# A change to a kernel

A Trainium2 kernel in raw Bass for eight cores. Each change is traced through the code before it is run; then its result is given, and at the end why.

## The inputs

From the reference program:

~~~python
D_MODEL = 2048
BATCH = 4
SEQ = 4096
DEPTH = 1
N_ATTN_HEADS = 8
HEAD_DIM = 128
ATTN_WIDTH = N_ATTN_HEADS * HEAD_DIM
POOL_WINDOWS = (2, 4, 8, 16)
N_POOL_GROUPS = len(POOL_WINDOWS)
POOL_GROUP_WIDTH = 256
POOL_WIDTH = N_POOL_GROUPS * POOL_GROUP_WIDTH
N_BRANCHES = 2
IN_WIDTH = 3 * ATTN_WIDTH + POOL_WIDTH + N_BRANCHES * D_MODEL
D_FF = 5632
CONV_WIDTH = 3
PLE_DIM = 256
Q_BLOCK = 128
EPS = 1e-6
kernel_name = "hybrid_stickbreak_pool_convffn_layer"
def setup_inputs(seed: int = 0) -> dict:
    key = jax.random.key(seed)
    ks = jax.random.split(key, 20)
    f32 = jnp.float32
    def w(k, shape, fan_in):
        return jax.random.normal(k, shape, f32) * (fan_in ** -0.5)
    def gain(k, shape):
        return 1.0 + 0.02 * jax.random.normal(k, shape, f32)
    return {
        "x": jax.random.normal(ks[0], (BATCH, SEQ, D_MODEL), f32),
        "p": jax.random.normal(ks[1], (DEPTH, BATCH, SEQ, PLE_DIM), f32),
        "norm_mix_pre": gain(ks[2], (DEPTH, D_MODEL)),
        "w_in": w(ks[3], (DEPTH, D_MODEL, IN_WIDTH), D_MODEL),
        "w_attn_branch": w(ks[4], (DEPTH, ATTN_WIDTH, D_MODEL), ATTN_WIDTH),
        "w_pool_group": w(ks[5], (DEPTH, N_POOL_GROUPS, POOL_GROUP_WIDTH, POOL_GROUP_WIDTH), POOL_GROUP_WIDTH),
        "pool_scale": gain(ks[6], (DEPTH, POOL_WIDTH)),
        "w_pool_branch": w(ks[7], (DEPTH, POOL_WIDTH, D_MODEL), POOL_WIDTH),
        "w_out": w(ks[8], (DEPTH, D_MODEL, D_MODEL), D_MODEL),
        "norm_mix_post": gain(ks[9], (DEPTH, D_MODEL)),
        "norm_ffn_pre": gain(ks[10], (DEPTH, D_MODEL)),
        "w_up": w(ks[11], (DEPTH, D_MODEL, 2 * D_FF), D_MODEL),
        "conv_w": w(ks[12], (DEPTH, CONV_WIDTH, 2 * D_FF), CONV_WIDTH),
        "conv_b": 0.01 * jax.random.normal(ks[13], (DEPTH, 2 * D_FF), f32),
        "w_down": w(ks[14], (DEPTH, D_FF, D_MODEL), D_FF),
        "norm_ffn_post": gain(ks[15], (DEPTH, D_MODEL)),
        "w_ple": w(ks[16], (DEPTH, PLE_DIM, D_MODEL), PLE_DIM),
        "w_ple_gate": w(ks[17], (DEPTH, D_MODEL, D_MODEL), D_MODEL),
        "norm_ple_post": gain(ks[18], (DEPTH, D_MODEL)),
    }
~~~

## The kernel

This version passes the check below. Parts that the changes do not touch are left out, as marked.

~~~python
import numpy as np
import contextlib
import concourse.bass as bass
import concourse.mybir as mybir
from concourse.bass_utils import run_bass_kernel_spmd
F32 = mybir.dt.float32
BF16 = mybir.dt.bfloat16
U8 = mybir.dt.uint8
AF = mybir.ActivationFunctionType
ALU = mybir.AluOpType
D = 2048
NH = 8
# ... lines 13 to 17 left out
SLOT = 4096
NSLOT = 4
NKV = 6
# ... lines 21 to 24 left out
KB = 1024
# ... lines 26 to 29 left out
WEIGHTS = {
# ... lines 31 to 41 left out
CHUNKS = {name: chunks_of(name) for name in WEIGHTS}
# ... lines 43 to 58 left out
    def mark(self, *key, by=1):
        self.n += by
        self.value[key] = self.n
        return by
    def at(self, *key):
        return self.value.get(key, 1) if self.h is None else self.value[key]
class Idle:
    def then_inc(self, h, n):
        return self
    def wait_ge(self, h, v):
        return None
# ... lines 70 to 77 left out
    def v(self, a=0, b=None):
        return self.ap[:, a:self.n if b is None else b]
def units_of(t):
    return [(h, c, b, 128 * b if c == 2 * t + 1 else 0)
            for h in range(NH) for c in range(2 * t + 1, -1, -1) for b in (3, 2, 1, 0)]
# ... lines 83 to 102 left out
    for key, w in keys:
# ... lines 104 to 118 left out
    for key, n in keys:
# ... lines 120 to 122 left out
def steps_in_kv():
# ... lines 124 to 126 left out
    late = [(("k", 7, h), 2) for h in range(5, 8)] + [(("v", 7, jj, cg), 2) for cg in range(2) for jj in range(4)]
# ... lines 128 to 131 left out
def build_program():
    nc = bass.Bass("TRN2", target_bir_lowering=False)
    dt_in = lambda name, shape: nc.dram_tensor(name, shape, F32, kind="ExternalInput").ap()
    internal = lambda name, shape, dt: nc.dram_tensor(name, shape, dt, kind="Internal").ap()
# ... lines 136 to 143 left out
    gains = dt_in("gains", [5, D])
# ... lines 145 to 152 left out
    scr = {name: internal("ws_" + name, [len(CHUNKS[name]), 128, SLOT], BF16) for name in WEIGHTS if name not in "kv"}
    for name in extra:
        scr[name] = internal("es_" + name, [128, extra[name]], BF16)
    scr["pT"] = internal("es_pT", [4, 128, 1024], BF16)
    with contextlib.ExitStack() as es:
        SBT = es.enter_context(nc.sbuf_tensor("SB", [128, SB_BYTES], U8))
        PS = es.enter_context(nc.psum_tensor("PS", [128, 8 * 512], F32))
# ... lines 160 to 167 left out
        gbc = alloc(D, F32)
# ... lines 169 to 182 left out
        def at(lo, nelem, dt):
            assert lo + nelem * (4 if dt == F32 else 2) <= SB_BYTES, lo
            return Buf(SBT, lo, nelem, dt)
# ... lines 186 to 197 left out
        r_y = base + 64 * KB
        r_a = r_y + 44 * KB
        xr = [at(r_xr, D, F32), at(r_xr + 8 * KB, D, F32), at(r_a + 28 * KB, D, F32)]
# ... lines 201 to 205 left out
        tcg = [at(r_y + i * 2 * KB, 512, F32) for i in range(6)]
        tcv = [at(r_y + (12 + i * 2) * KB, 512, F32) for i in range(6)]
        sga = [at(r_y + i * 2 * KB, 512, F32) for i in range(5)]
        sgb = [at(r_y + (10 + i * 2) * KB, 512, F32) for i in range(5)]
        tt = [at(r_y + (20 + i * 2) * KB, 512, F32) for i in range(5)]
        mh = at(r_y + 20 * KB, 7 * 512, BF16)
# ... lines 212 to 218 stand in the diff
        pgT = at(r_a + 16 * KB, 8 * 512, BF16)
        yh = at(r_a + 16 * KB, D, F32)
        wpg = at(r_a + 24 * KB, 2048, BF16)
        xns = [at(r_a + 24 * KB, D, BF16), at(r_a + 28 * KB, D, BF16)]
        pmat = at(r_a + 36 * KB, PM_N * 128, BF16)
        gbc2 = at(r_a + 36 * KB, D, F32)
        actT = at(r_a, NFC * 512, BF16)
        x2T = at(r_a, 16 * 512, BF16)
        wple = at(r_a + 16 * KB, 4096, BF16)
        pT = at(r_a + 24 * KB, 1024, BF16)
# ... lines 229 to 231 left out
        def sig(name):
            s = Sig(name)
            sigs.append(s)
            return s
        c_mats, c_cols, c_masks, mh_in = sig("mats_in"), sig("cols_in"), sig("masks_in"), sig("halo_masks_in")
        wk_in = [sig("wk_in%d" % i) for i in range(4)]
        wv_in = [sig("wv_in%d" % i) for i in range(4)]
        wq_in = [sig("wq_in%d" % i) for i in range(4)]
        ht_out, ht_in, hth_in = sig("ht_out"), sig("ht_in"), sig("hth_in")
        kept = [sig("kept%d" % i) for i in range(NSLOT)]
# ... lines 242 to 248 stand in the diff
        k_out, v_out = sig("k_out"), sig("v_out")
        pmat_in, wpg_in = sig("pmat_in"), sig("wpg_in")
        p_in, wple_in = sig("p_in"), sig("wple_in")
        x1_out = [sig("x1_out%d" % j) for j in range(4)]
        x2_out = [sig("x2_out%d" % j) for j in range(4)]
        y_out = [sig("y_out%d" % j) for j in range(4)]
        tr_pe, mm_pe, z_pe, cum_pe, av_pe = sig("tr_pe"), sig("mm_pe"), sig("z_pe"), sig("cum_pe"), sig("av_pe")
        sq_act, rstd_act, tr_act, ev_act = sig("sq_act"), sig("rstd_act"), sig("tr_act"), sig("ev_act")
        e_act, l_act, a_act, ln_act = sig("e_act"), sig("l_act"), sig("a_act"), sig("ln_act")
        tap_act, gelu_act, copy_act = sig("tap_act"), sig("gelu_act"), sig("copy_act")
        ms_dve, norm_dve, tr_dve, ev_dve = sig("ms_dve"), sig("norm_dve"), sig("tr_dve"), sig("ev_dve")
        sum_dve, o_dve, conv_dve, act_dve = sig("sum_dve"), sig("o_dve"), sig("conv_dve"), sig("act_dve")
        res_dve, red_dve, mul_dve, edge_dve = sig("res_dve"), sig("red_dve"), sig("mul_dve"), sig("edge_dve")
        def bank(b, lo=0, hi=512):
            return PS[:, b * 512 + lo:b * 512 + hi]
        def col(c, n=1):
            return small.v(c, c + n)
        def w3(buf, name, ci):
            nk, cw = CHUNKS[name][ci][1], WEIGHTS[name][5]
            return buf.v(0, nk * cw).rearrange("p (k c) -> p k c", c=cw)
        BANK, EMPTIED, IN_BANK, SLOT_AT, RING = {}, {}, {}, {}, []
        walk = {"first": True, "bank": 0}
        STEPS = {}
# ... lines 272 to 285 stand in the diff
            if walk["first"]:
                SLOT_AT[t, name, ci] = len(RING)
                RING.append((name, ci, last, t))
            r = SLOT_AT[t, name, ci]
            landed = (cast_in if is_cast(name, ci, t) else ring_in)[r % NSLOT]
            pe.wait_ge(landed.h, landed.at(r))
            return w3(ring[r % NSLOT], name, ci)
        def advance(bg, key, half=None):
# ... lines 294 to 595 left out
        def pe_o(pe, t):
            pe.wait_ge(ev_dve.h, ev_dve.at(*(("mixh", 3) if t == 0 else ("mix", t, 15))))
            for cg in range(4):
                last = ("oh", cg) if t == 0 else ("o", t, cg, 3)
                ws = [pe_slot(pe, t, "o", 2 * cg + i, *last) for i in range(2)]
# ... lines 601 to 610 stand in the diff
                advance(bg, ("first", t, j))
                pe_tr(pe, ("f", t), j, xny[j], norm_dve, ("f", t), j)
            if t == 0:
                pe_tr(pe, ("f", t), 4, xnh, norm_dve, ("f", t), 4)
# ... lines 615 to 632 left out
            for cg in range(4):
                for ksi in range(6):
                    ci = cg * 6 + ksi
                    ks, nk, _ = CHUNKS["d"][ci]
                    w = pe_slot(pe, t, "d", ci, "dk", t, cg, ksi, 3)
                    if cg == 0:
# ... lines 639 to 645 stand in the diff
                        ins.then_inc(mm_pe.h, mm_pe.mark("dk", t, cg, ksi, j))
        def pe_ple(pe, t, bg):
            for j in range(4):
                advance(bg, ("fill", t, j))
# ... lines 650 to 655 left out
            for cg in range(4):
                ws = [pe_slot(pe, t, "pgate", 2 * cg + i, "pgate", t, cg, 3) for i in range(2)]
                for j0 in (0, 2):
                    for j in (j0, j0 + 1):
                        b = pe_bank(pe, ("pgate", t, cg, j), ev_act, "pgate", t, cg, j)
                        pe_form_b(pe, b, x2T, 512, j, ws).then_inc(mm_pe.h, mm_pe.mark("pgate", t, cg, j))
# ... lines 662 to 758 left out
        def act_s1_norm(act, t, j, xi, xnb, before):
            tag = ("s1", t)
            act.wait_ge(xr_in[xi].h, xr_in[xi].at(tag, j))
            for s, key in before:
                act.wait_ge(s.h, s.at(*key))
            act.activation(out=xnb.v(), in_=xr[xi].v(), func=AF.Square, accum_out=col(j)).then_inc(
                sq_act.h, sq_act.mark(tag, j))
            act_rstd(act, tag, j, 16 + j, 8 + j)
        def act_q(act, t, i):
# ... lines 768 to 772 left out
            act.activation(out=qo.v(i * 512, (i + 1) * 512), in_=bank(BANK["q", t, i]), func=AF.Copy, scale=QSCALE).then_inc(
                ev_act.h, ev_act.mark("q", t, i))
        def act_kv_load(act, t, g, h, c):
            G = GBASE[t] + g
            if G >= NKV:
                act.wait_ge(av_pe.h, av_pe.at(LAST_UNIT[G - NKV]))
            act.dma_start(out=kvr[G % NKV].v(), in_=KVs[h, c]).then_inc(kvr_in[G % NKV].h, kvr_in[G % NKV].mark(G, by=16))
        LAST_UNIT = {}
        for t_ in (0, "h", 1, 2, 3):
            if t_ == "h":
# ... lines 783 to 798 stand in the diff
                    act.wait_ge(cum_pe.h, cum_pe.at(U))
                    if U >= 3:
                        act.wait_ge(av_pe.h, av_pe.at(U - 3))
                    if i >= 3 and i % 4 == 2 and (i - 3) // 4 + NKV < len(groups):
                        act_kv_load(act, t, (i - 3) // 4 + NKV, *groups[(i - 3) // 4 + NKV])
# ... lines 804 to 819 left out
        def act_halo_attention(act):
            units = HALO_UNITS
            n = len(units)
            for s in range(n + 3):
                if s == 0:
                    act.wait_ge(k_out.h, k_out.at(6))
                    act.wait_ge(v_out.h, v_out.at(6))
# ... lines 827 to 843 left out
        def act_s3(act, t, bg):
# ... lines 845 to 880 left out
            for M in range(4):
                for name, sg, user in (("ga", sga, "ab"), ("gp", sgb, "mix")):
                    for i in range(4):
# ... lines 884 to 886 left out
                        if M:
                            act.wait_ge(ev_dve.h, ev_dve.at(user, t, m - 4))
                        elif t:
                            act.wait_ge(res_dve.h, res_dve.at("p", t - 1, 3))
                        act.activation(out=sg[i].v(), in_=bank(BANK[name, t, m]), func=AF.Sigmoid).then_inc(
                            ev_act.h, ev_act.mark(name, t, m))
                    if t == 0:
                        act.wait_ge(mm_pe.h, mm_pe.at(name + "h", M, 1))
                        if M:
                            act.wait_ge(ev_dve.h, ev_dve.at(user + "h", M - 1))
                        act.activation(out=sg[4].v(), in_=bank(BANK[name + "h", M]), func=AF.Sigmoid).then_inc(
                            ev_act.h, ev_act.mark(name + "h", M))
        def act_sumsq(act, src_sig, skey, piece, c, *mark):
            act.wait_ge(src_sig.h, src_sig.at(*skey))
            act.wait_ge(sq_act.h, sq_act.n)
            act.activation(out=gsq.v(), in_=piece, func=AF.Square, accum_out=col(c)).then_inc(sq_act.h, sq_act.mark(*mark))
        def act_o(act, t):
            tag = ("s1", t + 1)
            for cg in range(4):
                if t < 3:
# ... lines 907 to 910 left out
                    else:
                        before = [(norm_dve, (tag, cg - 2)), (tr_pe, (tag, cg - 2, 1))]
                    act_s1_norm(act, t + 1, cg, cg % 2, xns[cg % 2], before)
# ... lines 914 to 925 stand in the diff
                    act_q(act, t + 1, 2 * j + 1)
                act.wait_ge(res_dve.h, res_dve.at("o", t, j))
                act.activation(out=(xny[j] if j < 4 else xnh).v(), in_=xr[XSLOT[j]].v(), func=AF.Square,
                               accum_out=col(j)).then_inc(sq_act.h, sq_act.mark(("f", t), j))
                act_rstd(act, ("f", t), j, 16 + j, 8 + j)
        def act_ffn(act, t, bg):
            act.wait_ge(res_dve.h, res_dve.at("o", t, 3))
# ... lines 933 to 954 left out
                            gelu_act.h, gelu_act.mark(t, f))
            for cg in range(4):
                for ksi in range(6):
# ... lines 958 to 965 stand in the diff
                advance(bg, ("fill", t, j))
                act.wait_ge(res_dve.h, res_dve.at("d", t, j))
                act.activation(out=xny[j].v(), in_=xr[XSLOT[j]].v(), func=AF.Copy).then_inc(copy_act.h, copy_act.mark(t, j))
# ... lines 969 to 971 left out
            late = []
            for cg in range(4):
                for j0 in (0, 2):
                    for j in (j0, j0 + 1):
                        n = cg * 4 + j
                        act.wait_ge(mm_pe.h, mm_pe.at("pgate", t, cg, j))
                        if n >= 4:
                            act.wait_ge(mul_dve.h, mul_dve.at(t, (n - 4) // 4, j))
                        act.activation(out=sgp[j].v(), in_=bank(BANK["pgate", t, cg, j]), func=AF.Sigmoid).then_inc(
# ... lines 981 to 984 left out
                    late = [(cg, j0), (cg, j0 + 1)]
# ... lines 986 to 998 left out
        XSLOT = (0, 1, 2, 0, 1)
# ... lines 1000 to 1115 left out
        def dve_s3(dve, t, bg):
# ... lines 1117 to 1119 left out
            for cc in range(1, 8, 2):
                advance(bg, ("pl", t, cc - 1))
                dve.wait_ge(mm_pe.h, mm_pe.at("pl", t, cc))
                dve.tensor_copy(plT.v(cc * 512, (cc + 1) * 512), bank(BANK["pl", t, cc])).then_inc(
# ... lines 1124 to 1129 left out
            for M in range(4):
# ... lines 1131 to 1135 left out
                for i in range(4):
                    m = 4 * M + i
                    dve_gated(dve, "pb", "gp", (t, m), (t, m), (t, m), sgb[i], sgb[i], None)
                    dve.wait_ge(ev_dve.h, ev_dve.at("pb", t, m))
                    dve.tensor_tensor(out=mxT.v(m * 512, (m + 1) * 512), in0=sgb[i].v(), in1=tt[i].v(),
                                      op=ALU.add).then_inc(ev_dve.h, ev_dve.mark("mix", t, m))
                if t == 0:
                    dve_gated(dve, "pbh", "gph", (M,), (M,), (M,), sgb[4], sgb[4], None)
                    dve.wait_ge(ev_dve.h, ev_dve.at("pbh", M))
                    dve.tensor_tensor(out=mxTh.v(M * 512, (M + 1) * 512), in0=sgb[4].v(), in1=tt[4].v(),
                                      op=ALU.add).then_inc(ev_dve.h, ev_dve.mark("mixh", M))
        def dve_gated(dve, name, gate, k1, k2, k3, dst, sg, before):
            dve.wait_ge(mm_pe.h, mm_pe.at(name, *k1))
            dve.wait_ge(ev_act.h, ev_act.at(gate, *k2))
            if before:
                dve.wait_ge(ev_dve.h, ev_dve.at(*before))
            dve.tensor_tensor(out=dst.v(), in0=bank(BANK[(name,) + k1]), in1=sg.v(), op=ALU.mult).then_inc(
                ev_dve.h, ev_dve.mark(name, *k3))
        def dve_o(dve, t):
            for cg in range(4):
                if t < 3:
                    dve_s1_norm(dve, t + 1, cg, cg % 2)
                for j in range(4):
# ... lines 1159 to 1178 stand in the diff
                    dve_ms(dve, ("f", t), i, i, 16 + i, 1, sq_act, ("f", t), i)
                    if i == 0:
                        dve.wait_ge(gain2_in.h, gain2_in.at(t))
                    dve_norm(dve, ("f", t), i, xr[XSLOT[i]].v(), 8 + i, xny[i] if i < 4 else xnh, gbc2)
        def dve_sum_res(dve, tag, nb, *last):
            dve.wait_ge(sq_act.h, sq_act.at(*last))
            dve.tensor_reduce(out=col(34, nb), in_=col(40, nb * 4).rearrange("p (j c) -> p j c", c=4),
                              axis=mybir.AxisListType.X, op=ALU.add).then_inc(red_dve.h, red_dve.mark(tag))
            dve_ms(dve, tag, 0, 34, 22, nb, red_dve, tag)
# ... lines 1188 to 1199 stand in the diff
                advance(bg, ("first", t, j))
                dve_tr(dve, ("f", t), j, h2T, 512, j)
            if t == 0:
                dve_tr(dve, ("f", t), 4, h2Th, 128, 0)
            corr4 = corr.v().rearrange("p (s c e) -> p s c e", s=4, e=2)
            wtap = lambda ch, tap: cf.v(CF_CONVW + ch * 3 + tap, CF_CONVW + ch * 3 + tap + 1)
            for Fg in range(22):
                for part in range(2):
                    if t == 0:
# ... lines 1209 to 1211 left out
                        for ml in range(2):
                            ch = part * NFC + 2 * Fg + ml
                            e = bank(BANK["uph", Fg, part], ml * 128, (ml + 1) * 128).rearrange("p (s r) -> p s r", r=32)
                            dve.tensor_scalar(out=corr4[:, :, ch, 1], in0=e[:, :, 31], scalar1=wtap(ch, 0), scalar2=None,
                                              op0=ALU.mult).then_inc(edge_dve.h, edge_dve.mark(Fg, part, ml, 0))
                            if Fg + part + ml:
                                dve.wait_ge(edge_dve.h, edge_dve.n - 1)
                            dve.tensor_scalar(out=tiny.v(0, 4), in0=e[:, :, 30], scalar1=wtap(ch, 0), scalar2=None,
                                              op0=ALU.mult).then_inc(edge_dve.h, edge_dve.mark(Fg, part, ml, 1))
                            dve.wait_ge(edge_dve.h, edge_dve.at(Fg, part, ml, 1))
                            dve.scalar_tensor_tensor(out=corr4[:, :, ch, 0], in0=e[:, :, 31], scalar=wtap(ch, 1),
                                                     in1=tiny.v(0, 4), op0=ALU.mult, op1=ALU.add).then_inc(
                                edge_dve.h, edge_dve.mark(*((Fg, part) if ml else (Fg, part, ml, 2))))
                    for f in (2 * Fg, 2 * Fg + 1):
# ... lines 1226 to 1230 left out
                        dve.scalar_tensor_tensor(out=tcb.v(1, 512), in0=bank(ps, 0, 511), scalar=wtap(ch, 1), in1=tcb.v(1, 512),
                                                 op0=ALU.mult, op1=ALU.add).then_inc(conv_dve.h, conv_dve.mark(t, part, f, 0))
                        dve.wait_ge(conv_dve.h, conv_dve.at(t, part, f, 0))
                        dve.scalar_tensor_tensor(out=tcb.v(2, 512), in0=bank(ps, 0, 510), scalar=wtap(ch, 0), in1=tcb.v(2, 512),
                                                 op0=ALU.mult, op1=ALU.add).then_inc(conv_dve.h, conv_dve.mark(t, part, f))
                        if t == 0:
                            dve.wait_ge(edge_dve.h, edge_dve.at(Fg, part))
                        dve.tensor_tensor(out=tcb.v(0, 2), in0=tcb.v(0, 2), in1=corr4[:, t, ch, :], op=ALU.add).then_inc(
                            edge_dve.h, edge_dve.mark(t, part, f))
                if Fg % 2:
                    for f in range(2 * Fg - 2, 2 * Fg + 2):
# ... lines 1242 to 1246 left out
                        dve.tensor_tensor(out=actT.v(f * 512, (f + 1) * 512), in0=tcg[f % 6].v(), in1=tcv[f % 6].v(),
                                          op=ALU.mult).then_inc(act_dve.h, act_dve.mark(t, f))
            for cg in range(4):
                for ksi in range(6):
                    for j in range(4):
# ... lines 1252 to 1262 stand in the diff
                if j:
                    dve_tr(dve, ("p", t), j - 1, x2T, 512, j - 1)
            dve_tr(dve, ("p", t), 3, x2T, 512, 3)
            for cg in range(4):
                for j in range(4):
                    dve.wait_ge(mm_pe.h, mm_pe.at("e", t, cg, j))
                    dve.wait_ge(ev_act.h, ev_act.at("pgate", t, cg, j))
                    dve.tensor_tensor(out=y.v(j * D + cg * 512, j * D + (cg + 1) * 512), in0=bank(BANK["e", t, cg, j]),
                                      in1=sgp[j].v(), op=ALU.mult).then_inc(mul_dve.h, mul_dve.mark(t, cg, j))
# ... lines 1272 to 1278 stand in the diff
            for t in range(4):
                dve_s3(dve, t, bg)
                dve_o(dve, t)
                bg = dve_attention(dve, t + 1) if t < 3 else iter(())
                dve_ffn(dve, t, bg)
                dve_ple(dve, t, bg)
        def conversions():
# ... lines 1286 to 1293 stand in the diff
            eng.wait_ge(conv_out[i % NCONV].h, conv_out[i % NCONV].at(i))
        def pool_cast(pool, o, i_, n, s, *key):
            for c0 in range(0, n, 1024):
                c1 = min(n, c0 + 1024)
                pool.dma_start(out=o[:, c0:c1], in_=i_[:, c0:c1]).then_inc(
                    s.h, s.mark(*(key if c1 == n else key + (c0,)), by=16))
# ... lines 1300 to 1303 left out
        def pool_convert(pool, name, ci):
            i = ORDER[name, ci]
            s = conv_out[i % NCONV]
            if i >= 2:
                s2 = conv_out[(i - 2) % NCONV]
                pool.wait_ge(s2.h, s2.at(i - 2))
            if name in WEIGHTS:
                pool_cast(pool, scr[name][ci], src[name][ci], CHUNKS[name][ci][1] * WEIGHTS[name][5], s, i)
            elif ci is not None:
                pool_cast(pool, scr[name][ci], src[name][ci], 1024, s, i)
            else:
                pool_cast(pool, scr[name], src[name], extra[name], s, i)
        def pool_program(pool):
            pool.dma_start(out=cm.v(0, CM_MASK), in_=cmat[:, 0:CM_MASK]).then_inc(c_mats.h, c_mats.mark(by=16))
# ... lines 1318 to 1323 left out
            for c in range(4):
                pool_cast(pool, wq[c].v(), src["q"][c], SLOT, wq_in[c], c)
            pool.wait_ge(mm_pe.h, mm_pe.at("qh", 3))
# ... lines 1327 to 1338 stand in the diff
                    n = CHUNKS[name][ci][1] * WEIGHTS[name][5]
# ... lines 1340 to 1345 stand in the diff
                return
            name, ci, last, t = RING[r - NSLOT]
            eng.wait_ge(mm_pe.h, mm_pe.at(*last))
            if is_kept(name, ci, t):
                eng.wait_ge(kept[r % NSLOT].h, kept[r % NSLOT].at(r - NSLOT))
        ring_at = [0]
        def sp_ring(sp, t, name, ci):
            upto = min(len(RING), SLOT_AT[t, name, ci] + NSLOT)
            while ring_at[0] < upto:
# ... lines 1355 to 1358 left out
                if not is_cast(nm, cj, rt):
# ... lines 1360 to 1365 left out
                    sp.dma_start(out=ring[r % NSLOT].v(0, n), in_=scr[nm][cj][:, 0:n]).then_inc(
# ... lines 1367 to 1369 left out
        def sp_keep(sp, r):
# ... lines 1371 to 1373 left out
            sp.dma_start(out=scr[nm][cj][:, 0:n], in_=ring[r % NSLOT].v(0, n)).then_inc(
                kept[r % NSLOT].h, kept[r % NSLOT].mark(r, by=16))
        def sp_x(sp, i, rows, tag, j, *before):
            for s, key in before:
                sp.wait_ge(s.h, s.at(*key))
            sp.dma_start(out=xr[i].v(), in_=rows).then_inc(xr_in[i].h, xr_in[i].mark(tag, j, by=16))
        def sp_gain(sp, gi, *tag):
            sp.dma_start(out=gbc.v(), in_=gains[gi].partition_broadcast(128)).then_inc(gain_in.h, gain_in.mark(*tag, by=16))
# ... lines 1382 to 1391 left out
        def sp_k_out(sp, c):
            sp.wait_ge(ev_act.h, ev_act.at("k", c, 6))
            sp.wait_ge(ev_dve.h, ev_dve.at("k", c, 7))
            sp.dma_start(out=KVs[:, c, :, 0:512].rearrange("h p x -> p h x"),
                         in_=kst.v().rearrange("p (h x) -> p h x", x=512)).then_inc(k_out.h, k_out.mark(c, by=16))
        def sp_kv(sp):
# ... lines 1398 to 1400 left out
            for c in range(8):
                for n in range(7 + 7 * c, 14 + 4 * c) if c < 2 else range(15 + 4 * c, min(37, 19 + 4 * c)):
                    sp_block(sp, n)
                if c == 7:
                    converted(sp, "mhalo", None)
                    sp.wait_ge(mm_pe.h, mm_pe.at("v", 6, 3, 1))
                    sp.dma_start(out=mh.v(), in_=scr["mhalo"]).then_inc(mh_in.h, mh_in.mark(by=16))
                sp_k_out(sp, c)
                if c == 1:
# ... lines 1410 to 1412 left out
                    sp.dma_start(out=HT0, in_=hT2[0].v()).then_inc(ht_out.h, ht_out.mark("tile", by=16))
                    sp.dma_start(out=HTH, in_=hTh0.v()).then_inc(ht_out.h, ht_out.mark(by=16))
                if c == 7:
# ... lines 1416 to 1418 left out
                    sp.dma_start(out=hT.v(), in_=HT0).then_inc(ht_in.h, ht_in.mark(by=16))
                sp.wait_ge(ev_act.h, ev_act.at("v", c, 2, 1))
                sp.wait_ge(ev_dve.h, ev_dve.at("v", c, 3, 1))
                sp.dma_start(out=KVs[:, c, :, 512:1024].rearrange("h p x -> p h x"),
                             in_=vst.v().rearrange("p (h x) -> p h x", x=512)).then_inc(v_out.h, v_out.mark(c, by=16))
                if c == 1:
                    for n in range(19, 23):
                        sp_block(sp, n)
                    sp.wait_ge(mm_pe.h, mm_pe.at("qh", 3))
                    sp.dma_start(out=cf.v(), in_=colf).then_inc(c_cols.h, c_cols.mark(by=16))
# ... lines 1429 to 1434 stand in the diff
                converted(sp, "pmat", None)
# ... lines 1436 to 1450 stand in the diff
                    sp_gain(sp, 0, "s1", t + 1)
# ... lines 1452 to 1458 stand in the diff
                    sp_x(sp, j % 2, xown[own(t + 1, j), :], ("s1", t + 1), j, (norm_dve, (("s1", t + 1), j - 2)))
            sp_ring(sp, t, "o", 7)
            if t < 3:
# ... lines 1462 to 1468 stand in the diff
                before = [] if t < 3 else [(y_out[3 if j == 0 else 1], (t - 1,))]
                sp_x(sp, j, xown[own(t, j), :], ("s3", t), j, *before)
            if t < 3:
# ... lines 1472 to 1474 left out
        def sp_ffn(sp, t):
            if t < 3:
                sp_ring(sp, t + 1, "q", 3)
            for j in range(4):
                sp.wait_ge(res_dve.h, res_dve.at("o", t, j))
                sp.dma_start(out=X1[own(t, j), :], in_=xr[XSLOT[j]].v()).then_inc(x1_out[j].h, x1_out[j].mark(t, by=16))
                if j == 0:
                    sp_x(sp, 0, xown[own(t, 3), :], ("s3", t), 3, (x1_out[0], (t,)), (norm_dve, (("f", t), 0)))
# ... lines 1483 to 1490 stand in the diff
            sp.wait_ge(mm_pe.h, mm_pe.at("dk", t, 3, 5, 3))
            sp_x(sp, 2, X1[own(t, 2), :], ("d", t), 2, (x1_out[2], (t,)))
            if t == 0:
                converted(sp, "wple", None)
            sp.dma_start(out=wple.v(), in_=scr["wple"]).then_inc(wple_in.h, wple_in.mark(t, by=16))
# ... lines 1496 to 1498 left out
            sp.dma_start(out=pT.v(), in_=scr["pT"][t]).then_inc(p_in.h, p_in.mark(t, by=16))
            for j in range(4):
                sp.wait_ge(res_dve.h, res_dve.at("d", t, j))
                sp.dma_start(out=X2[own(t, j), :], in_=xr[XSLOT[j]].v()).then_inc(x2_out[j].h, x2_out[j].mark(t, by=16))
# ... lines 1503 to 1514 left out
        def sp_program(sp):
# ... lines 1516 to 1521 left out
            for j in range(4):
                sp.wait_ge(res_dve.h, res_dve.at("p", 3, j))
                sp.dma_start(out=out[own(3, j), :], in_=xr[XSLOT[j]].v()).then_inc(y_out[j].h, y_out[j].mark(3, by=16))
# ... lines 1525 to 1541 left out
def _constants(half):
# ... lines 1543 to 1560 left out
    for c in range(7):
        for b in range(4):
            key = 512 * c + 128 * b + i
# ... lines 1564 to 1581 left out
def kernel(x, p, norm_mix_pre, w_in, w_attn_branch, w_pool_group, pool_scale, w_pool_branch, w_out,
# ... lines 1583 to 1586 left out
    gains = np.stack([f(norm_mix_pre)[0], f(norm_mix_post)[0], f(norm_ffn_pre)[0], f(norm_ffn_post)[0],
# ... lines 1588 to 1622 left out
~~~

## The check

Each version is built for the chip and then run in the instruction-level simulator with its race detector on. The run must end, and the outputs must be finite and agree with the reference within bounds. A version can fail by a data race, a semaphore race, a deadlock, NaN or inf, wrong values, a read of memory that it has not written, or a refusal by the build. The simulator fills memory that was never written with NaN and refuses most reads of bytes that still belong to an earlier tile.

## Change 1, to the kernel above

~~~diff
--- before.py
+++ after.py
@@ -212,7 +212,8 @@
         hTh = at(r_y + 30 * KB, 16 * 128, BF16)
         plTh = at(r_y + 34 * KB, 8 * 128, BF16)
         pgTh = at(r_y + 36 * KB, 8 * 128, BF16)
-        mxTh = at(r_y + 38 * KB, 16 * 128, BF16)
+        mxTh = at(r_y + 40 * KB, 16 * 128, BF16)
+        gbc3 = at(r_y + 32 * KB, D, F32)
         ub = at(r_a, 4 * 1024, BF16)
         plT = at(r_a + 8 * KB, 8 * 512, BF16)
         mxT = at(r_a, 16 * 512, BF16)
@@ -242,7 +243,7 @@
         conv_out = [sig("converted%d" % i) for i in range(NCONV)]
         xkv_in = [sig("xkv_in%d" % i) for i in range(3)]
         xr_in = [sig("xr_in%d" % i) for i in range(3)]
-        gain_in, gain2_in = sig("gain_in"), sig("gain2_in")
+        gain_in, gain2_in, gain3_in = sig("gain_in"), sig("gain2_in"), sig("gain3_in")
         ring_in = [sig("ring_in%d" % i) for i in range(NSLOT)]
         cast_in = [sig("cast_in%d" % i) for i in range(NSLOT)]
         kvr_in = [sig("kvr_in%d" % i) for i in range(NKV)]
@@ -272,14 +273,13 @@
         for _t in range(3):
             STEPS.update(steps_before(_t))
         STEPS.update(steps_in_kv())
-        def pe_bank(pe, key, emptier, *ekey):
+        def pe_bank(pe, key, emptier, *ekey, also=()):
             if walk["first"]:
                 BANK[key] = walk["bank"] % NDENSE
                 walk["bank"] += 1
-                EMPTIED[key] = IN_BANK.get(BANK[key])
-                IN_BANK[BANK[key]] = (emptier, ekey)
-            if EMPTIED[key]:
-                s, k = EMPTIED[key]
+                EMPTIED[key] = IN_BANK.get(BANK[key], [])
+                IN_BANK[BANK[key]] = [(emptier, ekey), *also]
+            for s, k in EMPTIED[key]:
                 pe.wait_ge(s.h, s.at(*k))
             return BANK[key]
         def pe_slot(pe, t, name, ci, *last):
@@ -601,10 +601,10 @@
                 for j in range(4):
                     if j == 2 and t < 3:
                         pe_tr(pe, ("s1", t + 1), cg, xns[cg % 2], norm_dve, ("s1", t + 1), cg)
-                    b = pe_bank(pe, ("o", t, cg, j), ev_dve, "o", t, cg, j)
+                    b = pe_bank(pe, ("o", t, cg, j), ev_dve, "o", t, cg, j, also=[(sq_act, ("yo", t, cg, j))])
                     pe_form_b(pe, b, mxT, 512, j, ws).then_inc(mm_pe.h, mm_pe.mark("o", t, cg, j))
                 if t == 0:
-                    b = pe_bank(pe, ("oh", cg), ev_dve, "oh", cg)
+                    b = pe_bank(pe, ("oh", cg), ev_dve, "oh", cg, also=[(sq_act, ("yoh", cg))])
                     pe_form_b(pe, b, mxTh, 128, 0, ws).then_inc(mm_pe.h, mm_pe.mark("oh", cg))
         def pe_ffn(pe, t, bg):
             for j in range(4):
@@ -639,7 +639,8 @@
                         pe.wait_ge(act_dve.h, act_dve.at(t, ks + nk - 1))
                     for j in range(4):
                         advance(bg, ("dk", t, cg, ksi, j))
-                        b = pe_bank(pe, ("d", t, cg, j), ev_dve, "d", t, cg, j) if ksi == 0 else BANK["d", t, cg, j]
+                        b = BANK["d", t, cg, j] if ksi else pe_bank(pe, ("d", t, cg, j), ev_dve, "d", t, cg, j,
+                                                                    also=[(sq_act, ("yd", t, cg, j))])
                         for k in range(nk):
                             ins = pe.matmul(bank(b), actT.v((ks + k) * 512 + j * 128, (ks + k) * 512 + (j + 1) * 128), w[:, k, :],
                                             start=(ksi == 0 and k == 0), stop=(ksi == 5 and k == nk - 1), skip_group_check=True)
@@ -783,16 +784,18 @@
                 LAST_UNIT.update({GBASE["h"] + i: UBASE["h"] + i for i in range(len(HALO_UNITS))})
             else:
                 LAST_UNIT.update({GBASE[t_] + g: UBASE[t_] + 4 * g + 3 for g in range(len(units_of(t_)) // 4)})
+        def act_kv_first(act, t):
+            act.wait_ge(k_out.h, k_out.at(7 if t else 1))
+            act.wait_ge(v_out.h, v_out.at(7 if t else 1))
+            for g in range(NKV):
+                act_kv_load(act, t, g, *units_of(t)[4 * g][0:2])
         def act_attention(act, t):
             units = units_of(t)
             n = len(units)
             groups = [units[i][0:2] for i in range(0, n, 4)]
             for s in range(n + 4):
-                if s == 0:
-                    act.wait_ge(k_out.h, k_out.at(7 if t else 1))
-                    act.wait_ge(v_out.h, v_out.at(7 if t else 1))
-                    for g in range(NKV):
-                        act_kv_load(act, t, g, *groups[g])
+                if s == 0 and t == 0:
+                    act_kv_first(act, 0)
                 i = s - 2
                 if 0 <= i < n:
                     lo, U = units[i][3], UBASE[t] + i
@@ -914,12 +917,13 @@
                 for j in range(4):
                     if j == 2 and t < 3:
                         act_tr(act, tag, cg, hT, 512, cg)
-                    act_sumsq(act, ev_dve, ("o", t, cg, j), y.v(j * D + cg * 512, j * D + (cg + 1) * 512), 40 + j * 4 + cg,
-                              "yo", t, cg, j)
+                    act_sumsq(act, mm_pe, ("o", t, cg, j), bank(BANK["o", t, cg, j]), 40 + j * 4 + cg, "yo", t, cg, j)
                 if t == 0:
-                    act_sumsq(act, ev_dve, ("oh", cg), yh.v(cg * 512, (cg + 1) * 512), 56 + cg, "yoh", cg)
+                    act_sumsq(act, mm_pe, ("oh", cg), bank(BANK["oh", cg]), 56 + cg, "yoh", cg)
             nb = 5 if t == 0 else 4
             act_rstd(act, ("ro", t), 0, 22, 28, nb)
+            if t < 3:
+                act_kv_first(act, t + 1)
             for j in range(nb):
                 if t < 3 and j < 4:
                     act_q(act, t + 1, 2 * j)
@@ -958,8 +962,7 @@
                     for j in range(4):
                         advance(bg, ("dk", t, cg, ksi, j))
                 for j in range(4):
-                    act_sumsq(act, ev_dve, ("d", t, cg, j), y.v(j * D + cg * 512, j * D + (cg + 1) * 512), 40 + j * 4 + cg,
-                              "yd", t, cg, j)
+                    act_sumsq(act, mm_pe, ("dk", t, cg, 5, j), bank(BANK["d", t, cg, j]), 40 + j * 4 + cg, "yd", t, cg, j)
         def act_ple(act, t, bg):
             act_rstd(act, ("rd", t), 0, 22, 28, 4)
             for j in range(4):
@@ -1159,20 +1162,22 @@
                     if j == 2 and t < 3:
                         dve_tr(dve, ("s1", t + 1), cg, hT, 512, cg)
                     dve.wait_ge(mm_pe.h, mm_pe.at("o", t, cg, j))
-                    dve.tensor_copy(y.v(j * D + cg * 512, j * D + (cg + 1) * 512), bank(BANK["o", t, cg, j])).then_inc(
+                    if cg + j == 0:
+                        dve.wait_ge(gain3_in.h, gain3_in.at(t))
+                    dve.tensor_tensor(out=y.v(j * D + cg * 512, j * D + (cg + 1) * 512), in0=bank(BANK["o", t, cg, j]),
+                                      in1=gbc3.v(cg * 512, (cg + 1) * 512), op=ALU.mult).then_inc(
                         ev_dve.h, ev_dve.mark("o", t, cg, j))
                 if t == 0:
                     dve.wait_ge(mm_pe.h, mm_pe.at("oh", cg))
                     if cg == 0:
                         dve.wait_ge(mm_pe.h, mm_pe.at("pb", 0, 15))
-                    dve.tensor_copy(yh.v(cg * 512, (cg + 1) * 512), bank(BANK["oh", cg])).then_inc(
+                    dve.tensor_tensor(out=yh.v(cg * 512, (cg + 1) * 512), in0=bank(BANK["oh", cg]),
+                                      in1=gbc3.v(cg * 512, (cg + 1) * 512), op=ALU.mult).then_inc(
                         ev_dve.h, ev_dve.mark("oh", cg))
             nb = 5 if t == 0 else 4
             dve_sum_res(dve, ("ro", t), nb, *(("yoh", 3) if t == 0 else ("yo", t, 3, 3)))
             for j in range(nb + 1):
                 if j < nb:
-                    if j == 0:
-                        dve.wait_ge(gain_in.h, gain_in.at("ro", t))
                     dve_res(dve, "o", t, j, y.v(j * D, (j + 1) * D) if j < 4 else yh.v(), ("s3", t))
                 if j:
                     i = j - 1
@@ -1188,12 +1193,18 @@
             dve.wait_ge(rstd_act.h, rstd_act.at(tag, 0))
         def dve_res(dve, name, t, j, yv, xtag):
             xs = XSLOT[j]
+            dve.wait_ge(xr_in[xs].h, xr_in[xs].at(xtag, j))
+            dve.wait_ge(ev_dve.h, ev_dve.n)
+            dve.scalar_tensor_tensor(out=xr[xs].v(), in0=yv, scalar=col(28 + j), in1=xr[xs].v(), op0=ALU.mult,
+                                     op1=ALU.add).then_inc(res_dve.h, res_dve.mark(name, t, j))
+        def dve_res_ple(dve, t, j, yv, xtag):
+            xs = XSLOT[j]
             dve.scalar_tensor_tensor(out=yv, in0=yv, scalar=col(28 + j), in1=gbc.v(), op0=ALU.mult,
-                                     op1=ALU.mult).then_inc(norm_dve.h, norm_dve.mark("y", name, t, j))
+                                     op1=ALU.mult).then_inc(norm_dve.h, norm_dve.mark("y", "p", t, j))
             dve.wait_ge(xr_in[xs].h, xr_in[xs].at(xtag, j))
-            dve.wait_ge(norm_dve.h, norm_dve.at("y", name, t, j))
+            dve.wait_ge(norm_dve.h, norm_dve.at("y", "p", t, j))
             dve.tensor_tensor(out=xr[xs].v(), in0=yv, in1=xr[xs].v(), op=ALU.add).then_inc(
-                res_dve.h, res_dve.mark(name, t, j))
+                res_dve.h, res_dve.mark("p", t, j))
         def dve_ffn(dve, t, bg):
             dve.wait_ge(res_dve.h, res_dve.at("o", t, 3))
             for j in range(4):
@@ -1252,11 +1263,13 @@
                         advance(bg, ("dk", t, cg, ksi, j))
                 for j in range(4):
                     dve.wait_ge(mm_pe.h, mm_pe.at("dk", t, cg, 5, j))
-                    dve.tensor_copy(y.v(j * D + cg * 512, j * D + (cg + 1) * 512), bank(BANK["d", t, cg, j])).then_inc(
+                    if cg + j == 0:
+                        dve.wait_ge(gain_in.h, gain_in.at("rd", t))
+                    dve.tensor_tensor(out=y.v(j * D + cg * 512, j * D + (cg + 1) * 512), in0=bank(BANK["d", t, cg, j]),
+                                      in1=gbc.v(cg * 512, (cg + 1) * 512), op=ALU.mult).then_inc(
                         ev_dve.h, ev_dve.mark("d", t, cg, j))
         def dve_ple(dve, t, bg):
             dve_sum_res(dve, ("rd", t), 4, "yd", t, 3, 3)
-            dve.wait_ge(gain_in.h, gain_in.at("rd", t))
             for j in range(4):
                 dve_res(dve, "d", t, j, y.v(j * D, (j + 1) * D), ("d", t))
                 advance(bg, ("fill", t, j))
@@ -1272,7 +1285,7 @@
             dve_sum_res(dve, ("rp", t), 4, "yp", t, 3, 3)
             dve.wait_ge(gain_in.h, gain_in.at("rp", t))
             for j in range(4):
-                dve_res(dve, "p", t, j, y.v(j * D, (j + 1) * D), ("p", t))
+                dve_res_ple(dve, t, j, y.v(j * D, (j + 1) * D), ("p", t))
         def dve_program(dve):
             bg = dve_first_attentions(dve)
             dve_kv(dve, bg)
@@ -1286,8 +1299,8 @@
             order = [("mhalo", None)] + [("u", c) for c in range(4)] + [("pmat", None), ("wpg", None)]
             for M in range(4):
                 order += [("ga", 2 * M), ("gp", 2 * M), ("ab", M), ("pb", M)]
-            return order + [("o", c) for c in range(8)] + [("wple", None)] + [("pT", i) for i in range(4)]
-        LATE = [("pgate", c) for c in range(8)]
+            return order + [("wple", None)] + [("pT", i) for i in range(4)]
+        LATE = [("o", c) for c in range(8)] + [("pgate", c) for c in range(8)]
         ORDER = {key: i for i, key in enumerate(conversions() + LATE)}
         def converted(eng, name, ci):
             i = ORDER[name, ci]
@@ -1327,12 +1340,10 @@
             pool.dma_start(out=cm.v(CM_MASK, CM_N), in_=cmat[:, CM_MASK:CM_N]).then_inc(c_masks.h, c_masks.mark(by=16))
             todo = conversions()
             for i, (name, ci) in enumerate(todo):
-                c, g = divmod(32 + 80 * i // len(todo), 16)
+                c, g = divmod(24 + 88 * i // len(todo), 16)
                 pool.wait_ge(mm_pe.h, mm_pe.at(*(("k", c, g) if g < 8 else ("v", c, g % 4, (g - 8) // 4))))
                 pool_convert(pool, name, ci)
-            for i, (name, ci) in enumerate(LATE):
-                pool.wait_ge(mm_pe.h, mm_pe.at("u", 0, i // 4, i % 4))
-                pool_convert(pool, name, ci)
+            late = list(LATE)
             for r, (name, ci, _, t) in enumerate(RING):
                 if is_cast(name, ci, t):
                     ring_free(pool, r)
@@ -1340,6 +1351,9 @@
                     for c0 in range(0, n, 1024):
                         pool.dma_start(out=ring[r % NSLOT].v(c0, c0 + 1024), in_=src[name][ci][:, c0:c0 + 1024]).then_inc(
                             cast_in[r % NSLOT].h, cast_in[r % NSLOT].mark(*((r,) if c0 + 1024 == n else (r, c0)), by=16))
+                    for key in late[0:2]:
+                        pool_convert(pool, *key)
+                    del late[0:2]
         def ring_free(eng, r):
             if r < NSLOT:
                 eng.wait_ge(mm_pe.h, mm_pe.at("k", 7, 7))
@@ -1429,6 +1443,11 @@
             sp.dma_start(out=hTh.v(), in_=HTH).then_inc(hth_in.h, hth_in.mark(by=16))
         def own(t, j):
             return slice(t * 512 + j * 128, t * 512 + (j + 1) * 128)
+        def sp_pool_mats(sp, t):
+            sp.dma_start(out=pmat.v(), in_=scr["pmat"]).then_inc(pmat_in.h, pmat_in.mark(t, by=16))
+            sp.dma_start(out=wpg.v(), in_=scr["wpg"]).then_inc(wpg_in.h, wpg_in.mark(t, by=16))
+        def sp_gain3(sp, t):
+            sp.dma_start(out=gbc3.v(), in_=gains[1].partition_broadcast(128)).then_inc(gain3_in.h, gain3_in.mark(t, by=16))
         def sp_s3(sp, t):
             sp_ring(sp, t, "u", 0)
             if t == 0:
@@ -1436,15 +1455,16 @@
                 converted(sp, "wpg", None)
                 sp.wait_ge(k_out.h, k_out.at(7))
                 sp.wait_ge(v_out.h, v_out.at(7))
+                sp_pool_mats(sp, t)
             else:
+                sp.wait_ge(mul_dve.h, mul_dve.at(t - 1, 3, 3))
+                sp_pool_mats(sp, t)
                 for j in range(4):
                     r0 = own(t - 1, j)
                     sp.wait_ge(res_dve.h, res_dve.at("p", t - 1, j))
                     sp.dma_start(out=out[r0, :], in_=xr[XSLOT[j]].v()).then_inc(y_out[j].h, y_out[j].mark(t - 1, by=16))
                     if j == 0:
                         sp_x(sp, 0, X2[own(t - 1, 3), :], ("p", t - 1), 3, (y_out[0], (t - 1,)), (x2_out[3], (t - 1,)))
-            sp.dma_start(out=pmat.v(), in_=scr["pmat"]).then_inc(pmat_in.h, pmat_in.mark(t, by=16))
-            sp.dma_start(out=wpg.v(), in_=scr["wpg"]).then_inc(wpg_in.h, wpg_in.mark(t, by=16))
             if t < 3:
                 if t:
                     sp.wait_ge(norm_dve.h, norm_dve.at("y", "p", t - 1, 3))
@@ -1452,7 +1472,12 @@
                 for j in range(2):
                     before = [(y_out[3], (t - 1,)), (y_out[1], (t - 1,))] if t else [(mm_pe, ("v", 7, 3, 1))]
                     sp_x(sp, j, xown[own(t + 1, j), :], ("s1", t + 1), j, *before)
+            if t:
+                sp_gain3(sp, t)
             sp_ring(sp, t, "o", 0)
+            if t == 0:
+                sp.wait_ge(mm_pe.h, mm_pe.at("pbh", 3))
+                sp_gain3(sp, t)
             if t < 3:
                 for j in range(2, 4):
                     sp_ring(sp, t, "o", 2 * j - 2)
@@ -1462,7 +1487,7 @@
                 sp.wait_ge(norm_dve.h, norm_dve.at(("s1", t + 1), 3))
             else:
                 sp.wait_ge(norm_dve.h, norm_dve.at("y", "p", t - 1, 3))
-            sp_gain(sp, 1, "ro", t)
+            sp_gain(sp, 3, "rd", t)
             sp.wait_ge(mm_pe.h, mm_pe.at(*(("plh", 1) if t == 0 else ("pl", t, 7))))
             sp.dma_start(out=gbc2.v(), in_=gains[2].partition_broadcast(128)).then_inc(gain2_in.h, gain2_in.mark(t, by=16))
             for j in range(2):
@@ -1483,8 +1508,6 @@
                 if j == 1 and t == 0:
                     sp_x(sp, 1, xhalo, ("s3", t), 4, (x1_out[1], (t,)), (norm_dve, (("f", t), 1)))
             sp_ring(sp, t, "d", 15 if t < 2 else 19)
-            sp.wait_ge(norm_dve.h, norm_dve.at(("f", t), 4 if t == 0 else 3))
-            sp_gain(sp, 3, "rd", t)
             sp_x(sp, 0, X1[own(t, 0), :], ("d", t), 0, (x1_out[3], (t,)), (x1_out[0], (t,)))
             sp_x(sp, 1, X1[own(t, 1), :], ("d", t), 1, (x1_out[1], (t,)))
             sp_ring(sp, t, "d", 23)
~~~

### Trace

1. The diff, hunk by hunk.
- `mxTh` moves to r_y+40K. New `gbc3` is at r_y+32K.
- `gain3_in` is added.
- `pe_bank` keeps a list of emptiers through `also`.
- The `o`, `oh` and `d` banks list `sq_act` as a second emptier.
- `act_kv_first` is split out and called in `act_o` for t+1.
- `act_sumsq` for `o`, `oh` and `d` reads PSUM after `mm_pe`.
- DVE evacuates those banks with a multiply by `gbc3` or `gbc`. `dve_res` is one instruction, and `dve_res_ple` keeps the old form.
- `o` conversions move to `LATE`, which is interleaved with the ring casts. The conversion pacing becomes `24 + 88*i`.
- SP: `sp_pool_mats` is issued earlier, `sp_gain3` is added, and gain 3 loads where gain 1 did.

2. Space. `gbc3` is 2048*4 = 8 KiB, at 32..40 of r_y. `mxTh` is 16*128*2 = 4 KiB, at 40..44. `r_a = r_y + 44 * KB`, so it ends exactly at the boundary. `tt` ends at 30K, `tcv` at 24K and `sgb` at 20K. `y` is 32 KiB, but its placement is left out. Old tenants of 32..40 include `hTh` (30..34), `plTh` (34..36) and `pgTh` (36..38).

3. Does the first `gbc3` load hit a live halo buffer? SP runs `sp.wait_ge(mm_pe.h, mm_pe.at("pbh", 3))` first. The Trainium skill's TensorE page says matmuls start and complete in program order. `pbh` 3 is the last projection of the last M, and `dve_gated` consumes it after `gph`, so the halo readers of `hTh` and `pgTh` are behind it. For t = 1 and 2, SP has waited on `("y", "p", t-1, 3)`. For t = 3 it has waited on all four `res_dve("p", 2, j)`. Both follow the old `gbc3` reads. DVE waits `gain3_in.at(t)` before its first read, which closes the load.

4. `gbc` sequence. The old order was s1, ro, rd, rp; now it is s1, rd, rp. The rd load follows `norm_dve.at(("s1", t + 1), 3)`, and for t = 3 it follows `("y","p",2,3)`. DVE norms in f use `gbc2`, so nothing needs gain 1 there. DVE waits `gain_in.at("rd", t)` at cg+j = 0. The rp load is left out, so whether its wait names a removed mark cannot be seen.

5. Arithmetic. The old form was y*rstd*gain + x with sumsq over raw y. Now y holds raw*gain, sumsq reads the raw bank, and `dve_res` gives (raw*gain)*rstd + x. Gain 1 goes with o and gain 3 with d, which matches the old indices. `dve.wait_ge(ev_dve.h, ev_dve.n)` orders the y writes before the fused read. The operands are one PSUM and one SBUF tensor, which is legal for DVE.

6. `pe_bank`. On the first walk, `IN_BANK.get(..., [])` gives an empty list, and later occupants give a list of pairs. The emptiers `("yo", t, cg, j)`, `("yoh", cg)` and `("yd", t, cg, j)` are exactly the keys `act_sumsq` marks for these banks. PE therefore cannot overwrite a bank before both readers finish.

7. Can the extra ACT wait close a cycle? In `act_o` at cg = 2, ACT needs xr for s1 block 2. SP loads it after `sp_ring(o,2)`, which reaches o5 and needs PE's last use of o1, in cg 0. That needs sumsq only from cg 0 or earlier. At cg = 3 the ring reaches o7 and needs the last use of o3, in cg 1, with the same result. In the d loop ACT issues `yd` for cg after `advance(bg, ("dk", t, cg, ...))`, the same place as DVE's evacuation. No cycle appears.

8. `act_kv_first` for t+1. Each load waits `av_pe.at(LAST_UNIT[G - NKV])`, units of attention already finished before `act_o(t)`. The G order and marks per `kvr_in` slot are unchanged. At s == 0 only t = 0 still loads, so nothing is loaded twice.

9. Pool conversions. For i = 0, divmod(24,16) gives ("v",1,0,0). The last i gives at most 111, so c = 6, g = 15 and ("v",6,3,1), an existing key. `ORDER` follows conversions()+LATE and the issue order matches. Could SP need o0 before Pool reaches it? `conversions` holds `ga` and `gp` only at 2M, so odd chunks look like casts, though `is_cast` is left out. That would give 8 casts before o, 2 late items each: 16 items, all of LATE. o0 comes after the first cast, which depends on no o chunk.

10. `sp_pool_mats` for t > 0 now waits `mul_dve.at(t - 1, 3, 3)`. `wpg` covers r_a 24..28 and overlaps `pT` (24..26), read by the `e` matmuls that this multiply waited for. `pmat` begins at 36K. `xr[2]` is 28..36, still live, and lies between them untouched.

11. Simultaneous readers of a bank. At t = 0, cg = 0, j = 0, PE marks `("o",0,0,0)`. ACT: `act_sumsq(act, mm_pe, ("o", t, cg, j), bank(BANK["o", t, cg, j]), ...)` waits for that mark and for its own previous `sq_act`. DVE: `dve.wait_ge(mm_pe.h, mm_pe.at("o", t, cg, j))`, then `in0=bank(BANK["o", t, cg, j])`. Is either ordered after the other? The removed argument was `ev_dve`, which made ACT follow DVE and read `y` in SBUF. The new code has no `ev_dve` wait on ACT and no `sq_act` wait on DVE for this bank. Both read all 128 partitions of the same 2 KiB bank once one matmul group ends.

12. The same holds at a middle trip ("o",1,2,1), at `oh` for each cg, and at the last, `("dk", 3, 3, 5, 3)`: ACT and DVE wait on the same mark. The two-emptier list guards PE only. The Trainium skill's PSUM page states that ScalarE-read against VectorE-read on one bank and quadrant raises `PSUM_COLLISION`, and that colliding readers mostly get wrong data. The printed tap and conv path shows DVE updating `tcb` already filled from the tap stage, so no such pair is visible there.

13. Ranking. Space, gains, ring order and conversions close, though partly on left-out lines. What remains is the unordered ACT/DVE read pair on each `o`, `oh` and `d` bank, met first in `act_o` at t = 0. No value is overwritten, so a detector that counts only pairs with a write would stay silent and the version would then pass. Counted as a bank conflict, it fails there. The forecast is a PSUM bank conflict, with real doubt about whether read against read is reported.

Verdict before the run: it fails with a data race (chance of passing: 42 in 100).

### Result

The version failed with a data race.

~~~text
PsumBankConflict: PSUM bank conflict (core 0): DVE READ(PS) and the earlier Activation READ(PS) both use PSUM bank 0, partitions 0-31, and nothing orders them: the earlier instruction is Activation instruction #732 and engine DVE is only synchronized with Activation instructions through #731.
Prior Instruction I-31727 : ACT Activation out=[dt.bfloat16@SB_set+14848:[[106240, 128], [1, 512]], dt.float32@SB_set+40:[[53120, 128], [1, 1]]] in=[dt.float32@PS_set:[[4096, 128], [1, 512]], 0, 1, 0] func=ActivationFunctionType.Square  update:S[sq_act]++1
Current Instruction I-42226 : DVE TensorTensor out=[dt.float32@SB_set+30464:[[53120, 128], [1, 512]]] in=[dt.float32@PS_set:[[4096, 128], [1, 512]], dt.float32@SB_set+38656:[[53120, 128], [1, 512]]] op=AluOpType.mult  update:S[ev_dve]++1
~~~

## Trying a fix

Step 11 found it, and step 12 its twins: the DVE multiply I-42226 and the ACT Square I-31727 both read bank 0, and DVE is synchronized only through #731, not #732. Each `act_sumsq` on an `o`, `oh` or `d` bank must wait for its own `ev_dve` mark.

~~~diff
--- before.py
+++ after.py
@@ -918,7 +918,7 @@
                     if j == 2 and t < 3:
                         act_tr(act, tag, cg, hT, 512, cg)
-                    act_sumsq(act, mm_pe, ("o", t, cg, j), bank(BANK["o", t, cg, j]), 40 + j * 4 + cg, "yo", t, cg, j)
+                    act_sumsq(act, ev_dve, ("o", t, cg, j), bank(BANK["o", t, cg, j]), 40 + j * 4 + cg, "yo", t, cg, j)
                 if t == 0:
-                    act_sumsq(act, mm_pe, ("oh", cg), bank(BANK["oh", cg]), 56 + cg, "yoh", cg)
+                    act_sumsq(act, ev_dve, ("oh", cg), bank(BANK["oh", cg]), 56 + cg, "yoh", cg)
             nb = 5 if t == 0 else 4
             act_rstd(act, ("ro", t), 0, 22, 28, nb)
@@ -963,5 +963,5 @@
                         advance(bg, ("dk", t, cg, ksi, j))
                 for j in range(4):
-                    act_sumsq(act, mm_pe, ("dk", t, cg, 5, j), bank(BANK["d", t, cg, j]), 40 + j * 4 + cg, "yd", t, cg, j)
+                    act_sumsq(act, ev_dve, ("d", t, cg, j), bank(BANK["d", t, cg, j]), 40 + j * 4 + cg, "yd", t, cg, j)
         def act_ple(act, t, bg):
             act_rstd(act, ("rd", t), 0, 22, 28, 4)
~~~

DVE waits for PE, ACT waits for DVE, and PE's next use of the bank waits for both, so each bank passes through one order. The ACT waits are those of the version before the change, and DVE's evacuation never needs the same block's sum, so no cycle is expected. Space and values do not change. What remains is a fault hidden behind the first: the moved loads, the early `act_kv_first` or the late conversions, which rest partly on left-out lines. Chance of passing: 80 in 100.

The patched version passed the check.

The patched version passed, so the run bears out the missing order, though it was not run on a chip. The patch cures the fault: ACT now follows DVE on each bank. The raw square from PSUM, the gain multiply and the other moves stay. It gives up only the overlap of the two reads of one bank. `pe_bank` must keep its `sq_act` entries, since ACT reads last. The `oh` and `d` edits were not tested alone. The attempt's "must wait for its own `ev_dve` mark" is too strict: the rule asks only that the two reads be ordered, in either direction.

## Why change 1 failed

The rule that decides is in the message and on the Trainium skill's PSUM page: two engines on one bank and quadrant need an order, reads included. That page measured ScalarE-read against VectorE-read raising `PSUM_COLLISION`, with mostly wrong data, so a chip would be harmed when the reads overlap.

In the passing kernel, ACT waited for `ev_dve` and squared `y` in SBUF, so DVE alone read the bank. This kernel on a chip: not run.

The trace in hindsight. Step 11 decided it, and step 12 rightly confined the two-emptier list to PE. Step 2's list of old tenants of 32..40 leaves out `mxTh`, which stood at 38..42 before this change moved it. Step 9 is false in part. It says "The last i gives at most 111, so c = 6, g = 15 and ("v",6,3,1)". `conversions()` now has 28 entries, so i = 27 gives 24 + 2376 // 28 = 108, hence c = 6, g = 12 and `("v", 6, 0, 1)`. Its count of 8 casts before `o` rested on the left-out `is_cast`; the patched version ran to its end with that order. The first run settles step 13's doubt: the checker reports read against read.

To carry over. When a second engine starts reading a PSUM bank directly, check that something orders the two engines' accesses to the same bank and quadrant, such as one reader's wait for the other's semaphore. A shared wait on the matmul, plus waits that hold PE back, leaves the two reads unordered.
